# A change to a kernel

A Trainium2 kernel in Tile. Each change is traced through the code before it is run; then its result is given, and at the end why.

## The inputs

From the reference program:

~~~python
D_MODEL = 1024
BATCH = 1
SEQ = 512
DEPTH = 1
RET_HEADS = 8
RET_DK = 64
RET_DV = 128
DN_HEADS = 8
DN_DK = 128
DN_DV = 128
CHUNK = 128
SHORT_CONV = 4
FFN_CONV = 3
D_FF = 2816
ROPE_BASE = 10000.0
EPS = 1e-6
GN_EPS = 1e-5
RET_QK = RET_HEADS * RET_DK
RET_V = RET_HEADS * RET_DV
DN_QK = DN_HEADS * DN_DK
DN_V = DN_HEADS * DN_DV
SPLITS = (RET_QK, RET_QK, RET_V, RET_V, DN_QK, DN_QK, DN_V, DN_V, DN_HEADS, DN_HEADS, D_MODEL, D_MODEL)
D_IN = sum(SPLITS)
DN_CONV_CH = 2 * DN_QK + DN_V
kernel_name = "retention_gated_deltanet_convffn_hybrid"
_drawn_inputs = setup_inputs
def setup_inputs(seed: int = 0) -> dict:
    key = jax.random.key(seed)
    ks = jax.random.split(key, 20)
    f32 = jnp.float32
    nrm = lambda k, shape, s: jax.random.normal(k, shape, f32) * s
    dt = jnp.exp(jax.random.uniform(ks[6], (DEPTH, DN_HEADS), f32, np.log(1e-3), np.log(1e-1)))
    return {
        "x": jax.random.normal(ks[0], (BATCH, SEQ, D_MODEL), f32),
        "g_mix": 1.0 + nrm(ks[1], (DEPTH, D_MODEL), 0.05),
        "w_in": nrm(ks[2], (DEPTH, D_MODEL, D_IN), D_MODEL ** -0.5),
        "ret_norm_g": 1.0 + nrm(ks[3], (DEPTH, RET_V), 0.05),
        "dn_conv_w": nrm(ks[4], (DEPTH, SHORT_CONV, DN_CONV_CH), SHORT_CONV ** -0.5),
        "dn_a_log": jnp.log(jax.random.uniform(ks[5], (DEPTH, DN_HEADS), f32, 1.0, 16.0)),
        "dn_dt_bias": dt + jnp.log(-jnp.expm1(-dt)),
        "dn_norm_g": 1.0 + nrm(ks[7], (DEPTH, DN_DV), 0.05),
        "w_ret_br": nrm(ks[8], (DEPTH, RET_V, D_MODEL), RET_V ** -0.5),
        "w_dn_br": nrm(ks[9], (DEPTH, DN_V, D_MODEL), DN_V ** -0.5),
        "w_o": nrm(ks[10], (DEPTH, D_MODEL, D_MODEL), D_MODEL ** -0.5),
        "g_ffn": 1.0 + nrm(ks[11], (DEPTH, D_MODEL), 0.05),
        "w_up": nrm(ks[12], (DEPTH, D_MODEL, 2 * D_FF), D_MODEL ** -0.5),
        "ffn_conv_w": nrm(ks[13], (DEPTH, FFN_CONV, 2 * D_FF), FFN_CONV ** -0.5),
        "ffn_conv_b": nrm(ks[14], (DEPTH, 2 * D_FF), 0.01),
        "w_down": nrm(ks[15], (DEPTH, D_FF, D_MODEL), D_FF ** -0.5),
        "g_final": 1.0 + nrm(ks[16], (D_MODEL,), 0.05),
    }
def setup_inputs(seed=0):
    import zlib
    import numpy as np
    out = dict(_drawn_inputs(seed))
    spreads = {}
    factors = {'ret_norm_g': 3.634, 'dn_norm_g': 3.374, 'ffn_conv_b': 8.0}
    for name, (base, spread) in spreads.items():
        noise = np.random.default_rng([zlib.crc32(name.encode()), seed]).standard_normal(out[name].shape)
        drawn = base * np.exp(spread * noise) if base else spread * noise
        out[name] = __import__('jax').numpy.asarray(drawn.astype(out[name].dtype))
    for name, factor in factors.items():
        out[name] = (out[name] * factor).astype(out[name].dtype)
    return out
~~~

## The kernel

This version passes the check below.

~~~python
from contextlib import ExitStack
import numpy as np
import concourse.bacc as bacc
import concourse.bass as bass
import concourse.tile as tile
from concourse import bass_utils, mybir
F32 = mybir.dt.float32
F32R = mybir.dt.float32r
AF = mybir.ActivationFunctionType
ALU = mybir.AluOpType
PSUM = bass.MemoryType.PSUM
DRAM = bass.MemoryType.DRAM
P = 128
T = 512
D = 1024
NT = T // P
KT = D // P
H = 8
RDK = 64
DFF = 2816
NF = DFF // P
EPS = 1e-6
GN_EPS = 1e-5
DK_SCALE = 128 ** -0.5
RQ, RK, RV, RG, DQ, DK_, DV_, DZ, DB, GR, GD = (
    0, 512, 1024, 2048, 3072, 4096, 5120, 6144, 7168, 7184, 8208)
P_CW, P_RG, P_DG, P_FW, P_FB, P_BA, P_N = 0, 96, 104, 105, 237, 281, 409
C_ID, C_U, C_QD, C_VD, C_GC, C_RC, C_RS, C_N = 0, 128, 256, 768, 776, 780, 1036, 1292
def weight_blocks():
    b = []
    for h in range(H):
        b += [("c", "w_in", o + h * P) for o in (DK_, DQ, DV_)]
    for o in (RQ, RK, RV, RV + 512):
        b += [("r", "w_in", 2 * i, o) for i in range(4)]
    b += [("c", "w_in", DZ + c * P) for c in range(8)]
    b += [("c", "w_in", RG + c * P) for c in range(8)]
    for c in range(8):
        b += [("c", "w_in", GD + c * P), ("c", "w_in", GR + c * P),
              ("c", "w_dn_br", c * P), ("c", "w_ret_br", c * P)]
    for o in (0, 512):
        b += [("r", "w_o", 2 * i, o) for i in range(4)]
    for j in range(NF):
        b += [("c", "w_up", j * P), ("c", "w_up", DFF + j * P)]
    for o in (0, 512):
        b += [("r", "w_down", 2 * i, o) for i in range(NF // 2)]
    return b
BLOCKS = weight_blocks()
def body(nc, tc, ctx, io):
    vec, act, pe, pool, sp = nc.vector, nc.scalar, nc.tensor, nc.gpsimd, nc.sync
    const = ctx.enter_context(tc.tile_pool(name="const", bufs=1))
    heap = ctx.enter_context(tc.tile_pool(name="heap", bufs=1))
    wp = ctx.enter_context(tc.tile_pool(name="wp", bufs=1))
    mini = ctx.enter_context(tc.tile_pool(name="mini", bufs=1))
    psp = ctx.enter_context(tc.tile_pool(name="psp", bufs=8, space=PSUM))
    dram = ctx.enter_context(tc.tile_pool(name="dram", bufs=1, space=DRAM))
    mix = ExitStack()
    small = mix.enter_context(tc.tile_pool(name="small", bufs=1))
    late = []
    HEAP, HEAP2, RAWB, WB = 56, 20, 3, 4
    def S(name, dt=F32):
        return heap.tile([P, T], dt, name=name, tag="s", bufs=HEAP)
    def S2(name, dt=F32):
        return late[0].tile([P, T], dt, name=name, tag="s2", bufs=HEAP2)
    def s4(name, n=4, bufs=16):
        return mini.tile([P, n], F32, name=name, tag=f"n{n}", bufs=bufs)
    def PS(name):
        return psp.tile([P, T], F32, name=name, tag="ps")
    def v3(ap, n=4):
        return ap.rearrange("p (n f) -> p n f", n=n)
    def bc(ap, f=P):
        return ap.unsqueeze(2).to_broadcast([ap.shape[0], ap.shape[1], f])
    def ck(n, f=P):
        return slice(n * f, (n + 1) * f)
    clock = [0.0]
    tasks = []
    def spawn(gen, after=0.0):
        tasks.append([clock[0] + after, gen])
    def poll():
        for task in list(tasks):
            if task[0] <= clock[0]:
                try:
                    d = next(task[1])
                    task[0] = max(task[0], clock[0] - 1.0) + d
                except StopIteration:
                    tasks.remove(task)
    def passed(us):
        clock[0] += us
    def hold(cond):
        n = 0
        while not cond():
            passed(0.2)
            poll()
            n += 1
            assert n < 100000
    ready = {}
    traced = [0]
    def ensure(upto):
        while traced[0] <= min(upto, len(BLOCKS) - 1):
            i = traced[0]
            traced[0] += 1
            with tc.high_priority():
                raw = wp.tile([P, D], F32, name="wraw", tag="wraw", bufs=RAWB)
                sp.dma_start(raw, io["w"][i])
                hi = wp.tile([P, D], F32R, name="whi", tag="whi", bufs=WB)
                act.copy(hi, raw)
                lo = wp.tile([P, D], F32R, name="wlo", tag="wlo", bufs=WB)
                vec.tensor_tensor(lo, raw, hi.bitcast(F32), ALU.subtract)
            ready[i] = (hi, lo)
    cursor = [0]
    def take(kind):
        i = cursor[0]
        cursor[0] += 1
        assert BLOCKS[i][0] == kind
        ensure(i + WB)
        hi, lo = ready.pop(i)
        n = 8 if kind == "c" else 2
        return v3(hi, n), v3(lo, n)
    def mm3(ps, whi, wlo, xhi, xlo, start, stop):
        pe.matmul(ps, whi, xhi, start=start, stop=False)
        pe.matmul(ps, whi, xlo, start=False, stop=False)
        pe.matmul(ps, wlo, xhi, start=False, stop=stop)
    def dense_c(x, name):
        whi, wlo = take("c")
        ps = PS(name)
        for k in range(KT):
            mm3(ps, whi[:, k], wlo[:, k], x[0][k], x[1][k], k == 0, k == KT - 1)
            passed(0.65)
            poll()
        return ps
    def dense_r(pss, x, k0=0, nb=4, last=KT, done=None):
        for i in range(nb):
            whi, wlo = take("r")
            for t in range(NT):
                for kk in range(2):
                    k = k0 + 2 * i + kk
                    mm3(pss[t], x[0][k][:, ck(t)], x[1][k][:, ck(t)], whi[:, kk], wlo[:, kk],
                        k == 0, k == last - 1)
                    passed(0.65)
                if done and i == nb - 1:
                    spawn(done(t))
                poll()
    cst = const.tile([P, 256], F32, name="cst")
    cst2 = small.tile([P, C_N - 256], F32, name="cst2")
    prm = const.tile([P, P_N], F32, name="prm")
    ident = cst[:, C_ID:C_ID + P]
    umask = cst[:, C_U:C_U + P]
    ones = const.tile([P, P], F32, name="ones")
    vec.memset(ones, 1.0)
    mhalf = const.tile([P, 4], F32, name="mhalf")
    vec.memset(mhalf, -0.5)
    def rsqrt(out, ms):
        pool.tensor_tensor(out, ms, mhalf[:, :out.shape[1]], ALU.pow)
    def load_rows(src, n, S=S):
        g = [S(f"{n}{i}") for i in range(2)]
        for i in range(2):
            sp.dma_start(g[i], src[ck(i, T)].partition_broadcast(P))
        return g
    def row_scale(ssq):
        r = s4("rs", 2)
        vec.scalar_tensor_tensor(r[:, :1], ssq[:, :1], EPS, ssq[:, 1:], ALU.add, ALU.add)
        rsqrt(r[:, 1:], r[:, :1])
        return r[:, 1:]
    def half_ssq(ssq, i, half, junk):
        act.activation(junk, half, AF.Square, scale=1.0 / 32.0, accum_out=ssq[:, i:i + 1])
    def scale_rows(halves, rr, g, xs):
        for i in range(2):
            vec.scalar_tensor_tensor(xs[i], halves[i], rr, g[i], ALU.mult, ALU.mult)
    def split(dst_hi, dst_lo, src):
        act.copy(dst_hi, src)
        vec.tensor_tensor(dst_lo, src, dst_hi.bitcast(F32), ALU.subtract)
    def transpose4(src, name):
        pt = PS(name)
        for n in range(NT):
            pe.transpose(pt[:, ck(n)], src[:, ck(n)], ident)
        passed(0.43)
        return pt
    xv = io["x"].rearrange("(t p) d -> t p d", p=P)
    x_in = [[S(f"x{t}{i}") for i in range(2)] for t in range(NT)]
    for t in range(NT):
        for i in range(2):
            sp.dma_start(x_in[t][i], xv[t, :, ck(i, T)])
        if t == 0:
            gmix = load_rows(io["g_mix"], "gmix")
            sp.dma_start(cst, io["cst"][:, :256])
    sp.dma_start(prm, io["prm"])
    xs_all = []
    for t in range(NT):
        xs = [S(f"xs{t}{i}") for i in range(2)]
        ssq = s4("ssqx", 2)
        for i in range(2):
            half_ssq(ssq, i, x_in[t][i], xs[i])
        scale_rows(x_in[t], row_scale(ssq), gmix, xs)
        xs_all.append(xs)
    ensure(0)
    alog = const.tile([P, H], F32, name="alog")
    sp.dma_start(alog, io["dn_a_log"].partition_broadcast(P))
    dtb = const.tile([P, H], F32, name="dtb")
    sp.dma_start(dtb, io["dn_dt_bias"].partition_broadcast(P))
    ensure(1)
    sp.dma_start(cst2, io["cst"][:, 256:])
    ba_r = v3(prm[:, P_BA:P_BA + P], 8)
    ba_hi = const.tile([P, 8, 16], F32R, name="ba_hi")
    ba_lo = const.tile([P, 8, 16], F32R, name="ba_lo")
    split(ba_hi, ba_lo, ba_r)
    uhi = [S(f"uhi{k}", F32R) for k in range(KT)]
    ulo = [S(f"ulo{k}", F32R) for k in range(KT)]
    u = (uhi, ulo)
    for hf in range(2):
        for k2 in range(KT // 2):
            pt = PS("pt")
            for kk in range(2):
                k = 2 * k2 + kk
                for t in range(2):
                    pe.transpose(pt[:, ck(2 * kk + t)], xs_all[2 * hf + t][k // 4][:, ck(k % 4)], ident)
            for kk in range(2):
                k = 2 * k2 + kk
                split(uhi[k][:, ck(hf, 256)], ulo[k][:, ck(hf, 256)], pt[:, ck(kk, 256)])
    def t48(name):
        return const.tile([P, NT, H], F32, name=name)
    def hn(name):
        return const.tile([P, H, NT], F32, name=name)
    def flat(a):
        return a.rearrange("p h n -> p (h n)")
    beta, G, eG, egl, ekd = hn("beta"), hn("G"), hn("eG"), hn("egl"), hn("ekd")
    g_dram = dram.tile([32, P], F32, name="g_dram")
    e_dram = dram.tile([32, P], F32, name="e_dram")
    have = set()
    def decays(pba):
        ba_c = const.tile([16, T], F32, name="ba_c")
        act.copy(ba_c, pba[:16])
        yield 0.9
        pbt = PS("pbt")
        for t in range(NT):
            pe.transpose(pbt[:, ck(t, 16)], ba_c[:, ck(t)], ident[:16, :16])
        ba = const.tile([P, NT, 16], F32, name="ba")
        e = const.tile([P, NT, 16], F32, name="e")
        ea = const.tile([P, H], F32, name="ea")
        act.activation(ea, alog, AF.Exp)
        vec.tensor_copy(ba, pbt[:, :64].rearrange("p (t c) -> p t c", c=16))
        vec.tensor_tensor(ba[:, :, 8:], ba[:, :, 8:], dtb.unsqueeze(1).to_broadcast([P, NT, H]), ALU.add)
        vec.scalar_tensor_tensor(e, ba, -1.0, ba, ALU.mult, ALU.min)
        act.activation(e, e, AF.Exp)
        z, z2, pl = t48("z"), t48("z2"), t48("pl")
        ec = e[:, :, 8:]
        vec.tensor_scalar(z, ec, 2.0, None, ALU.add)
        vec.reciprocal(z, z)
        vec.tensor_tensor(z, z, ec, ALU.mult)
        vec.tensor_tensor(z2, z, z, ALU.mult)
        vec.tensor_scalar(pl, z2, 2.0 / 17.0, 2.0 / 15.0, ALU.mult, ALU.add)
        for m in (13, 11, 9, 7, 5, 3, 1):
            vec.tensor_tensor(pl, pl, z2, ALU.mult)
            vec.tensor_scalar(pl, pl, 2.0 / m, None, ALU.add)
        vec.tensor_tensor(pl, pl, z, ALU.mult)
        vec.scalar_tensor_tensor(pl, ba[:, :, 8:], 0.0, pl, ALU.max, ALU.add)
        gneg = hn("gneg")
        vec.scalar_tensor_tensor(gneg.rearrange("p h n -> p n h"), pl, -1.0,
                                 ea.unsqueeze(1).to_broadcast([P, NT, H]), ALU.mult, ALU.mult)
        num, den = t48("num"), t48("den")
        vec.scalar_tensor_tensor(num, ba[:, :, :8], 0.0, e[:, :, :8], ALU.is_ge, ALU.max)
        vec.tensor_scalar(den, e[:, :, :8], 1.0, None, ALU.add)
        vec.reciprocal(den, den)
        vec.tensor_tensor(beta.rearrange("p h n -> p n h"), num, den, ALU.mult)
        yield 6.0
        pg = PS("pg")
        pe.matmul(pg[:, :32], umask, flat(gneg), start=True, stop=True)
        pe.matmul(pg[:, 32:64], ones, flat(gneg), start=True, stop=True)
        gl = hn("gl")
        vec.tensor_copy(flat(G), pg[:, :32])
        vec.tensor_copy(flat(gl), pg[:, 32:64])
        vec.tensor_tensor(ekd, gl, G, ALU.subtract)
        act.activation(eG, G, AF.Exp)
        act.activation(egl, gl, AF.Exp)
        act.activation(ekd, ekd, AF.Exp)
        yield 1.5
        pgt = PS("pgt")
        pe.transpose(pgt[:32, :P], flat(G), ident)
        pe.transpose(pgt[:32, P:2 * P], flat(eG), ident)
        gt = const.tile([32, 2 * P], F32, name="gt")
        vec.tensor_copy(gt, pgt[:32, :2 * P])
        sp.dma_start(g_dram, gt[:, :P])
        sp.dma_start(e_dram, gt[:, P:])
        have.add("G")
    em, egb = {}, {}
    def row_of(d, h):
        return d[4 * h:4 * h + 4, :].rearrange("n f -> (n f)").partition_broadcast(P)
    def decay_tiles(hs):
        while "G" not in have:
            yield 0.3
        for h in hs:
            gb = S(f"gb{h}")
            sp.dma_start(gb, row_of(g_dram, h))
            for n in range(NT):
                vec.tensor_scalar(gb[:, ck(n)], gb[:, ck(n)], G[:, h, n:n + 1], None, ALU.subtract)
            vec.scalar_tensor_tensor(gb, gb, -1.0, gb, ALU.mult, ALU.min)
            act.activation(gb, gb, AF.Exp)
            em[h] = gb
            yield 0.0
    def conv_silu(ps, ci, name):
        w = prm[:, P_CW + 4 * ci:P_CW + 4 * ci + 4]
        acc = S(name)
        act.activation(acc, ps, AF.Identity, scale=w[:, 3:4])
        for j in (2, 1, 0):
            s = 3 - j
            vec.scalar_tensor_tensor(acc[:, s:], ps[:, :T - s], w[:, j:j + 1], acc[:, s:], ALU.mult, ALU.add)
        act.activation(acc, acc, AF.Silu)
        return acc
    GH = 4
    NS = GH * NT
    NP = 4 * NS
    tts = [small.tile([P, NT, P], F32, name=f"tt{i}") for i in range(GH)]
    tas = [small.tile([P, NT, 64], F32, name=f"ta{i}") for i in range(GH)]
    for tl in tts + tas:
        pool.memset(tl, 0.0)
    a_dram = [dram.tile([4, GH, NT, 32, 32], F32, name=f"a_dram{g}") for g in range(2)]
    x_dram = [dram.tile([4, GH, NT, 32, 32], F32, name=f"x_dram{g}") for g in range(2)]
    R32 = [ck(b, 32) for b in range(4)]
    heads = [dict(h=h, got=set()) for h in range(H)]
    def k_front(hd, ps):
        h = hd["h"]
        kT = hd["kT"] = conv_silu(ps, 8 + h, f"k{h}")
        yield 5.0
        pkk = PS("pkk")
        for n in range(NT):
            pe.matmul(pkk[:, ck(n)], kT[:, ck(n)], kT[:, ck(n)], start=True, stop=True)
        passed(0.87)
        A = hd["A"] = S(f"A{h}")
        ssk = s4("ssk")
        for n in range(NT):
            vec.scalar_tensor_tensor(A[:, ck(n)], pkk[:, ck(n)], 1.0, ident, ALU.mult, ALU.mult,
                                     accum_out=ssk[:, n:n + 1])
        vec.tensor_scalar(ssk, ssk, EPS, None, ALU.add)
        rk = s4("rk")
        rsqrt(rk, ssk)
        while h not in em:
            yield 0.3
        c1, c2, s = (mini.tile([P, 4], F32, name=n, tag=n, bufs=10) for n in ("c1", "c2", "sr"))
        vec.tensor_tensor(c1, beta[:, h], rk, ALU.mult)
        vec.tensor_tensor(s, c1, rk, ALU.mult)
        vec.scalar_tensor_tensor(c2, s, -1.0, eG[:, h], ALU.mult, ALU.mult)
        for n in range(NT):
            vec.scalar_tensor_tensor(A[:, ck(n)], pkk[:, ck(n)], s[:, n:n + 1], em[h][:, ck(n)], ALU.mult, ALU.mult)
        pool.affine_select(v3(em[h]), v3(em[h]), [[0, NT], [1, P]], ALU.is_ge, 0.0, base=0, channel_multiplier=-1)
        hd["c1"], hd["c2"] = c1, c2
        for b in range(4):
            sp.dma_start(a_dram[h // GH][b, h % GH].rearrange("n i j -> i n j"), v3(A)[R32[b], :, R32[b]])
        hd["got"].add("k")
    def q_front(hd, ps):
        h = hd["h"]
        gb = S(f"egb{h}")
        sp.dma_start(gb, row_of(e_dram, h))
        qT = hd["qT"] = conv_silu(ps, h, f"q{h}")
        yield 5.0
        pqt = transpose4(qT, "pqt")
        ssq = s4("ssqq")
        junk = S("junk")
        for n in range(NT):
            act.activation(junk[:, ck(n)], pqt[:, ck(n)], AF.Square, accum_out=ssq[:, n:n + 1])
        vec.tensor_scalar(ssq, ssq, EPS, None, ALU.add)
        rq = s4("rq")
        rsqrt(rq, ssq)
        rqs = hd["rqs"] = mini.tile([P, 4], F32, name="rqs", tag="rqs", bufs=10)
        vec.tensor_scalar(rqs, rq, DK_SCALE, None, ALU.mult)
        while "k" not in hd["got"]:
            yield 0.3
        pqk = PS("pqk")
        for n in range(NT):
            pe.matmul(pqk[:, ck(n)], hd["kT"][:, ck(n)], qT[:, ck(n)], start=True, stop=True)
        passed(0.87)
        hd["attn"] = em.pop(h)
        vec.tensor_tensor(hd["attn"], pqk, hd["attn"], ALU.mult)
        vec.tensor_tensor(qT, qT, gb, ALU.mult)
        hd["got"].add("q")
    def v_front(hd, ps):
        vT = conv_silu(ps, 16 + hd["h"], f"v{hd['h']}")
        yield 5.0
        while "k" not in hd["got"]:
            yield 0.3
        pvt = transpose4(vT, "pvt")
        hd["vtok"] = S(f"vtok{hd['h']}")
        vec.tensor_tensor(v3(hd["vtok"]), v3(pvt), bc(hd["c1"]), ALU.mult)
        hd["got"].add("v")
    def solve(g):
        group = heads[g * GH:(g + 1) * GH]
        while not all("k" in hd["got"] for hd in group):
            yield 0.3
        while g > 0 and not all("o" in hd["got"] for hd in heads[(g - 1) * GH:g * GH]):
            yield 0.3
        sa = [heap.tile([P, 32, 16], F32, name=f"sa{i}", tag="s", bufs=HEAP) for i in range(2)]
        adv = a_dram[g].rearrange("b h n i j -> (b h n) i j")
        for i in range(2):
            sp.dma_start(sa[i][:NP], adv[:, :, ck(i, 16)])
        xx = small.tile([P, 32, 32], F32, name="xx", tag="xx", bufs=1)
        tmp = small.tile([P, 32, 32], F32, name="xtmp", tag="xtmp", bufs=1)
        pool.memset(xx[:NP], 0.0)
        pool.memset(xx.rearrange("p a b -> p (a b)")[:NP, ::33], 1.0)
        yield 5.0
        for j in range(31):
            shp = [NP, j + 1, 31 - j]
            a = sa[j // 16][:NP, j + 1:, j % 16].unsqueeze(1).to_broadcast(shp)
            tv, xv_ = tmp[:NP, :j + 1, j + 1:], xx[:NP, :j + 1, j + 1:]
            vec.tensor_tensor(tv, a, xx[:NP, :j + 1, j:j + 1].to_broadcast(shp), ALU.mult)
            vec.tensor_tensor(xv_, xv_, tv, ALU.subtract)
            yield 0.6
        sp.dma_start(x_dram[g].rearrange("b h n i j -> (b h n) (i j)"), xx[:NP].rearrange("p a b -> p (a b)"))
        for i, hd in enumerate(group):
            for b in range(4):
                sp.dma_start(tts[i][R32[b], :, R32[b]], x_dram[g][b, i].rearrange("n j i -> j n i"))
        yield 5.5
        for i, hd in enumerate(group):
            spawn(solve_up(hd, i), i * 1.0)
    def solve_up(hd, i):
        tt, ta, A = tts[i], tas[i], v3(hd["A"])
        R = R32
        vec.transpose(ta[R[0], :, :32], tt[R[0], :, R[0]])
        vec.transpose(ta[R[1], :, 32:], tt[R[1], :, R[1]])
        vec.transpose(ta[R[2], :, :32], tt[R[2], :, R[2]])
        pm, pn = PS("pm0"), PS("pn0")
        for n in range(NT):
            c = ck(n, 32)
            pe.matmul(pm[:32, c], A[R[1], n, R[0]], tt[R[1], n, R[1]], start=True, stop=True)
            pe.matmul(pn[:32, c], A[R[3], n, R[2]], tt[R[3], n, R[3]], start=True, stop=True)
        passed(0.5)
        m1 = S("m1")
        vec.tensor_scalar(m1[R[0], :128], pm[:32, :128], -1.0, None, ALU.mult)
        vec.tensor_scalar(m1[R[2], :128], pn[:32, :128], -1.0, None, ALU.mult)
        yield 1.3
        pm, pn = PS("pm1"), PS("pn1")
        for n in range(NT):
            c = ck(n, 32)
            c2_ = slice(256 + n * 32, 288 + n * 32)
            pe.matmul(pm[:32, c], ta[R[0], n, :32], m1[R[0], c], start=True, stop=True)
            pe.matmul(pn[:32, c], ta[R[2], n, :32], m1[R[2], c], start=True, stop=True)
            pe.matmul(pm[:32, c2_], m1[R[0], c], ta[R[0], n, :32], start=True, stop=True)
        passed(0.7)
        act.copy(tt[R[0], :, R[1]], v3(pm[:32, :128]))
        act.copy(tt[R[2], :, R[3]], v3(pn[:32, :128]))
        act.copy(ta[R[1], :, :32], v3(pm[:32, 256:384]))
        yield 1.5
        pm = PS("pm2")
        for n in range(NT):
            pe.matmul(pm[:64, ck(n, 64)], A[64:, n, :64], tt[64:, n, 64:], start=True, stop=True)
        passed(0.45)
        vec.tensor_scalar(m1[:64, 128:384], pm[:64, :256], -1.0, None, ALU.mult)
        pkt = transpose4(hd["kT"], "pkt")
        hd["ktok"] = S(f"ktok{hd['h']}")
        vec.tensor_tensor(v3(hd["ktok"]), v3(pkt), bc(ekd[:, hd["h"]]), ALU.mult)
        yield 0.8
        pm = PS("pm3")
        for n in range(NT):
            pe.matmul(pm[:64, ck(n, 64)], ta[:64, n], m1[:64, 128 + n * 64:192 + n * 64], start=True, stop=True)
        passed(0.45)
        act.copy(tt[:64, :, 64:], v3(pm[:64, :256]))
        while not {"q", "v"} <= hd["got"]:
            yield 0.3
        yield 0.8
        yield from scan(hd, i)
    doT = {}
    def scan(hd, i):
        h = hd["h"]
        o = S(f"o{h}")
        ssqo = s4("ssqo")
        st = None
        for n in range(NT):
            c = ck(n)
            ps = v3(PS("psc"))
            R = hd["vtok"][:, c]
            if n > 0:
                pe.matmul(ps[:, 0], hd["kT"][:, c], st, start=True, stop=True)
                passed(0.22)
                R = small.tile([P, P], F32, name="R", tag="R", bufs=5)
                vec.scalar_tensor_tensor(R, ps[:, 0], hd["c2"][:, n:n + 1], hd["vtok"][:, c], ALU.mult, ALU.add)
                yield 0.6
            pe.matmul(ps[:, 1], tts[i][:, n], R, start=True, stop=True)
            passed(0.22)
            vn = small.tile([P, P], F32, name="vn", tag="vn", bufs=5)
            act.copy(vn, ps[:, 1])
            yield 0.6
            if n < NT - 1:
                pe.matmul(ps[:, 3], hd["ktok"][:, c], vn, start=True, stop=True)
            if n > 0:
                pe.matmul(ps[:, 2], hd["qT"][:, c], st, start=True, stop=False)
            pe.matmul(ps[:, 2], hd["attn"][:, c], vn, start=(n == 0), stop=True)
            passed(0.65)
            if n < NT - 1:
                sn = small.tile([P, P], F32, name="Sn", tag="Sn", bufs=8)
                if n == 0:
                    vec.tensor_copy(sn, ps[:, 3])
                else:
                    vec.scalar_tensor_tensor(sn, st, egl[:, h, n:n + 1], ps[:, 3], ALU.mult, ALU.add)
                st = sn
            act.activation(o[:, c], ps[:, 2], AF.Identity, scale=hd["rqs"][:, n:n + 1])
            junk = small.tile([P, P], F32, name="junk", tag="junk", bufs=2)
            act.activation(junk, o[:, c], AF.Square, accum_out=ssqo[:, n:n + 1])
            yield 0.6
        ms = s4("mso")
        vec.tensor_scalar(ms, ssqo, 1.0 / P, EPS, ALU.mult, ALU.add)
        r = s4("ro")
        rsqrt(r, ms)
        vec.tensor_tensor(v3(o), v3(o), bc(r), ALU.mult)
        hd["got"].add("o")
        yield 2.5
        pt = transpose4(o, "pot")
        d = S(f"doT{h}")
        act.activation(d, pt, AF.Identity, scale=prm[:, P_DG:P_DG + 1])
        doT[h] = d
        for key in ("kT", "qT", "A", "attn", "vtok", "ktok"):
            hd.pop(key)
    rc = cst2[:, C_RC - 256:C_RC].rearrange("p (t c) -> p t c", t=NT)
    rs = cst2[:, C_RS - 256:C_RS].rearrange("p (t c) -> p t c", t=NT)
    qdec = cst2[:, C_QD - 256:C_QD - 256 + T]
    vdec = cst2[:, C_VD - 256:C_VD - 248]
    gch = cst2[:, C_GC - 256:C_GC - 252]
    rqT, rkT, krot = [None] * NT, [None] * NT, [None] * NT
    rv = [[None, None] for _ in range(NT)]
    def rotary(ps, t, name):
        def hv(a):
            return a.rearrange("p (h c) -> p h c", c=64)
        x, y = S(name), S("roty")
        v, yv = hv(ps), hv(y)
        vec.tensor_tensor(hv(x), v, rc[:, t].unsqueeze(1).to_broadcast([P, 8, 64]), ALU.mult)
        vec.tensor_tensor(yv[:, :, :32], v[:, :, 32:], rs[:, t, :32].unsqueeze(1).to_broadcast([P, 8, 32]), ALU.mult)
        vec.tensor_tensor(yv[:, :, 32:], v[:, :, :32], rs[:, t, 32:].unsqueeze(1).to_broadcast([P, 8, 32]), ALU.mult)
        vec.tensor_tensor(x, x, y, ALU.add)
        return x
    def rq_front(pss):
        def done(t):
            x = rotary(pss[t], t, "qrot")
            yield 3.0
            pt = transpose4(x, "prqT")
            q = S(f"rqT{t}")
            vec.tensor_tensor(q, pt, qdec, ALU.mult)
            rqT[t] = v3(q)
        return done
    def rk_front(pss):
        def done(t):
            x = rotary(pss[t], t, f"krot{t}")
            yield 3.0
            pt = transpose4(x, "prkT")
            k = S(f"rkT{t}")
            act.copy(k, pt)
            rkT[t], krot[t] = v3(k), v3(x)
        return done
    def rv_front(c):
        def of(pss):
            def done(t):
                v = S(f"rv{t}{c}")
                vec.tensor_tensor(v3(v), v3(pss[t]), bc(vdec[:, 4 * c:4 * c + 4]), ALU.mult)
                rv[t][c] = v
                yield 0.0
            return done
        return of
    roT = {}
    states = {}
    def ret_scores(h):
        hp, e = divmod(h, 2)
        r = ck(e, 64)
        ps = PS("prs")
        for n in range(NT):
            pe.matmul(ps[:, ck(n)], rkT[n][r, hp], rqT[n][r, hp], start=True, stop=True)
        passed(0.87)
        sT = S("sT")
        vec.tensor_tensor(v3(sT), v3(ps), umask.unsqueeze(1).to_broadcast([P, NT, P]), ALU.mult)
        return sT
    def ret_state(hp):
        sts = states[hp] = [None]
        for n in range(NT - 1):
            vv = rv[n][hp // 2][:, slice((2 * hp % 4) * P, (2 * hp % 4 + 2) * P)]
            pk = PS("pkv")
            pe.matmul(pk[:, :256], krot[n][:, hp], vv, start=True, stop=True)
            passed(0.43)
            st = small.tile([P, P], F32, name="rS", tag="rS", bufs=7)
            for e in range(2):
                r = ck(e, 64)
                if n == 0:
                    vec.tensor_copy(st[r], pk[r, ck(e)])
                else:
                    vec.tensor_tensor(st[r], pk[r, ck(e)], sts[n][r], ALU.add)
            act.activation(st, st, AF.Identity, scale=gch[:, hp:hp + 1])
            sts.append(st)
            yield 0.4
    def ret_out(h, sT):
        hp, e = divmod(h, 2)
        r = ck(e, 64)
        po = PS("pro")
        st6 = small.tile([P, NT, 6], F32, name="st6", tag="st6", bufs=4)
        mv = small.tile([P, NT, 2], F32, name="mv", tag="mv", bufs=4)
        for n in range(NT):
            vv = rv[n][hp // 2][:, ck(h % 4)]
            pe.matmul(po[:, ck(n)], sT[:, ck(n)], vv, start=True, stop=(n == 0))
            if n > 0:
                pe.matmul(po[:, ck(n)], rqT[n][r, hp], states[hp][n][r], start=False, stop=True)
        passed(1.5)
        for n in range(NT):
            vec.bn_stats(st6[:, n], po[:, ck(n)])
        for n in range(NT):
            vec.bn_aggr(mv[:, n], st6[:, n])
        rr, var = s4("rgn"), s4("rvar")
        vec.tensor_scalar(var, mv[:, :, 1], GN_EPS, None, ALU.add)
        rsqrt(rr, var)
        ro = S("ro")
        for n in range(NT):
            vec.tensor_scalar(ro[:, ck(n)], po[:, ck(n)], mv[:, n, 0:1], rr[:, n:n + 1], ALU.subtract, ALU.mult)
        yield 4.0
        pt = transpose4(ro, "proT")
        d = S(f"roT{h}")
        act.activation(d, pt, AF.Identity, scale=prm[:, P_RG + h:P_RG + h + 1])
        roT[h] = d
    def ret_back():
        while any(a is None for a in (*rqT, *rkT, *(b for a in rv for b in a))):
            yield 0.3
        yield 1.0
        for hp in range(4):
            sTs = []
            for h in (2 * hp, 2 * hp + 1):
                sTs.append(ret_scores(h))
                yield 1.0
            yield from ret_state(hp)
            yield 0.5
            for h in (2 * hp, 2 * hp + 1):
                spawn(ret_out(h, sTs[h % 2]))
                yield 2.0
            yield 1.0
        for key in (rqT, rkT, krot, rv):
            key.clear()
    pba = PS("pba")
    for hf in range(2):
        for k in range(KT):
            c = ck(hf, 256)
            mm3(pba[:16, c], ba_hi[:, k], ba_lo[:, k], uhi[k][:, c], ulo[k][:, c], k == 0, k == KT - 1)
    spawn(decays(pba))
    spawn(decay_tiles(range(GH)), 10.0)
    for h, hd in enumerate(heads):
        if h == GH - 1:
            spawn(decay_tiles(range(GH, H)))
        for f, n in ((k_front, "pk"), (q_front, "pq"), (v_front, "pv")):
            ps = dense_c(u, n)
            spawn(f(hd, ps))
        if h % GH == GH - 1:
            spawn(solve(h // GH))
    for front in (rq_front, rk_front, rv_front(0), rv_front(1)):
        pss = [PS("pr") for _ in range(NT)]
        dense_r(pss, u, done=front(pss))
    spawn(ret_back())
    dd, rr_ = ([None] * 8, [None] * 8), ([None] * 8, [None] * 8)
    def gate_out(ps, c, src, x, name):
        sz = S("sz")
        act.activation(sz, ps, AF.Silu)
        while c not in src:
            yield 0.3
        vec.tensor_tensor(sz, sz, src.pop(c), ALU.mult)
        hi, lo = S(f"{name}h{c}", F32R), S(f"{name}l{c}", F32R)
        split(hi, lo, sz)
        x[0][c], x[1][c] = hi, lo
    for src, x, name in ((doT, dd, "dd"), (roT, rr_, "rr")):
        for c in range(8):
            spawn(gate_out(dense_c(u, "pz"), c, src, x, name))
    hold(lambda: not tasks)
    mix.close()
    late.append(ctx.enter_context(tc.tile_pool(name="heap2", bufs=1, reuse_waits="tile")))
    m = ([None] * 8, [None] * 8)
    def merge(c, sgs, pys):
        for sg, py in zip(sgs, pys):
            vec.tensor_tensor(sg, sg, py, ALU.mult)
        vec.tensor_tensor(sgs[0], sgs[0], sgs[1], ALU.add)
        hi, lo = S2(f"mh{c}", F32R), S2(f"ml{c}", F32R)
        split(hi, lo, sgs[0])
        m[0][c], m[1][c] = hi, lo
        yield 0.0
    for c in range(8):
        sgs, pys = [], []
        for _ in range(2):
            ps = dense_c(u, "pgate")
            sg = S2("sg")
            act.activation(sg, ps, AF.Sigmoid)
            sgs.append(sg)
        for x in (dd, rr_):
            pys.append(dense_c(x, "py"))
        spawn(merge(c, sgs, pys))
    hold(lambda: not tasks)
    gffn = load_rows(io["g_ffn"], "gffn")
    h1 = [[S(f"h1_{t}{i}") for i in range(2)] for t in range(NT)]
    for t in range(NT):
        for i in range(2):
            sp.dma_start(h1[t][i], xv[t, :, ck(i, T)])
    u2hi = [S(f"u2hi{k}", F32R) for k in range(KT)]
    u2lo = [S(f"u2lo{k}", F32R) for k in range(KT)]
    ssqs = [s4("ssq1", 2) for _ in range(NT)]
    def o_done(pss, i):
        def done(t):
            vec.tensor_tensor(h1[t][i], pss[t], h1[t][i], ALU.add)
            junk = S("junk")
            half_ssq(ssqs[t], i, h1[t][i], junk)
            if i == 0:
                return
            xs = [S("hs0"), S("hs1")]
            scale_rows(h1[t], row_scale(ssqs[t]), gffn, xs)
            yield 3.5
            for k4 in range(2):
                pt = transpose4(xs[k4], "pt")
                for kk in range(4):
                    k = 4 * k4 + kk
                    split(u2hi[k][:, ck(t)], u2lo[k][:, ck(t)], pt[:, ck(kk)])
        return done
    for i in range(2):
        pss = [PS("po") for _ in range(NT)]
        dense_r(pss, m, done=o_done(pss, i))
    hold(lambda: not tasks)
    u2 = (u2hi, u2lo)
    def ffn_conv(ps, ci):
        w = prm[:, P_FW + 3 * ci:P_FW + 3 * ci + 3]
        acc = S2("acc")
        act.activation(acc, ps, AF.Identity, scale=w[:, 2:3], bias=prm[:, P_FB + ci:P_FB + ci + 1])
        for j in (1, 0):
            s = 2 - j
            vec.scalar_tensor_tensor(acc[:, s:], ps[:, :T - s], w[:, j:j + 1], acc[:, s:], ALU.mult, ALU.add)
        return acc
    ahi, alo = [], []
    for j in range(NF):
        a = ffn_conv(dense_c(u2, "pa"), j)
        act.activation(a, a, AF.Silu)
        b = ffn_conv(dense_c(u2, "pb"), NF + j)
        vec.tensor_tensor(b, a, b, ALU.mult)
        SA = S if j < 15 else S2
        hi, lo = SA(f"ah{j}", F32R), SA(f"al{j}", F32R)
        split(hi, lo, b)
        ahi.append(hi)
        alo.append(lo)
    aa = (ahi, alo)
    gfin = load_rows(io["g_final"], "gfin")
    ov = io["out"].rearrange("(t p) d -> t p d", p=P)
    ssqf = [s4("ssqf", 2) for _ in range(NT)]
    def f_done(pss, i):
        def done(t):
            vec.tensor_tensor(h1[t][i], pss[t], h1[t][i], ALU.add)
            junk = S("junk")
            half_ssq(ssqf[t], i, h1[t][i], junk)
            if i == 0:
                return
            xs = [S("os0"), S("os1")]
            scale_rows(h1[t], row_scale(ssqf[t]), gfin, xs)
            for k in range(2):
                sp.dma_start(ov[t, :, ck(k, T)], xs[k])
            yield 0.0
        return done
    for i in range(2):
        pss = [PS("pd") for _ in range(NT)]
        dense_r(pss, aa, 0, NF // 2, NF, f_done(pss, i))
    hold(lambda: not tasks)
def constants():
    f8 = np.float64
    idx = np.arange(P, dtype=f8)
    c = np.zeros((P, C_N), np.float32)
    c[:, C_ID:C_ID + P] = np.eye(P)
    c[:, C_U:C_U + P] = idx[:, None] <= idx[None, :]
    gamma = 1.0 - 2.0 ** (-5.0 - np.arange(H, dtype=f8))
    qd = gamma[:, None] ** (idx[None, :] + 1.0) * RDK ** -0.5
    for hp in range(4):
        for e in range(2):
            c[64 * e:64 * e + 64, C_QD + hp * P:C_QD + (hp + 1) * P] = qd[2 * hp + e]
            c[64 * e:64 * e + 64, C_GC + hp] = gamma[2 * hp + e] ** P
    c[:, C_VD:C_VD + H] = gamma[None, :] ** -(idx[:, None] + 1.0)
    inv = (np.float32(10000.0) ** (-np.arange(0, RDK, 2, dtype=np.float32) / np.float32(RDK))).astype(np.float32)
    ang = (np.arange(T, dtype=np.float32)[:, None] * inv[None, :]).astype(f8)
    cos = np.concatenate([np.cos(ang)] * 2, 1).reshape(NT, P, RDK).transpose(1, 0, 2)
    sin = np.concatenate([-np.sin(ang), np.sin(ang)], 1).reshape(NT, P, RDK).transpose(1, 0, 2)
    c[:, C_RC:C_RC + 256] = cos.reshape(P, 256)
    c[:, C_RS:C_RS + 256] = sin.reshape(P, 256)
    return c
def pack_weights(ws):
    w = np.empty((len(BLOCKS), P, D), np.float32)
    for i, b in enumerate(BLOCKS):
        if b[0] == "c":
            m = ws[b[1]][:, b[2]:b[2] + P].reshape(KT, P, P)
        else:
            m = ws[b[1]][b[2] * P:(b[2] + 2) * P, b[3]:b[3] + 512].reshape(2, P, 512)
        w[i] = m.transpose(1, 0, 2).reshape(P, D)
    return w
def pack_params(dn_conv_w, ret_norm_g, dn_norm_g, ffn_conv_w, ffn_conv_b, w_in):
    p = np.empty((P, P_N), np.float32)
    p[:, P_CW:P_CW + 96] = dn_conv_w.T.reshape(24, P, 4).transpose(1, 0, 2).reshape(P, 96)
    p[:, P_RG:P_RG + 8] = ret_norm_g.reshape(8, P).T
    p[:, P_DG] = dn_norm_g
    p[:, P_FW:P_FW + 132] = ffn_conv_w.T.reshape(44, P, 3).transpose(1, 0, 2).reshape(P, 132)
    p[:, P_FB:P_FB + 44] = ffn_conv_b.reshape(44, P).T
    p[:, P_BA:P_BA + P] = w_in[:, DB:DB + 16].reshape(KT, P, 16).transpose(1, 0, 2).reshape(P, P)
    return p
def kernel(**inputs):
    a = {k: np.asarray(v) for k, v in inputs.items()}
    ws = {k: a[k][0] for k in ("w_in", "w_dn_br", "w_ret_br", "w_o", "w_up", "w_down")}
    arrays = {
        "x": np.ascontiguousarray(a["x"][0]),
        "w": pack_weights(ws),
        "prm": pack_params(a["dn_conv_w"][0], a["ret_norm_g"][0], a["dn_norm_g"][0],
                           a["ffn_conv_w"][0], a["ffn_conv_b"][0], ws["w_in"]),
        "cst": constants(),
        "g_mix": np.ascontiguousarray(a["g_mix"][0]),
        "g_ffn": np.ascontiguousarray(a["g_ffn"][0]),
        "g_final": np.ascontiguousarray(a["g_final"]),
        "dn_a_log": np.ascontiguousarray(a["dn_a_log"][0]),
        "dn_dt_bias": np.ascontiguousarray(a["dn_dt_bias"][0]),
    }
    nc = bacc.Bacc("TRN2", target_bir_lowering=False, num_devices=1)
    io = {k: nc.dram_tensor(k, v.shape, F32, kind="ExternalInput").ap() for k, v in arrays.items()}
    io["out"] = nc.dram_tensor("out", (T, D), F32, kind="ExternalOutput").ap()
    with tile.TileContext(nc) as tc:
        with ExitStack() as ctx:
            body(nc, tc, ctx, io)
    r = bass_utils.run_bass_kernel_spmd(nc, [arrays], core_ids=[0])
    return r.results[0]["out"].reshape(1, T, D)
~~~

## The check

Each version is built for the chip and then run in the instruction-level simulator with its race detector on. The run must end, and the outputs must be finite and agree with the reference within bounds. A version can fail by a data race, a semaphore race, a deadlock, NaN or inf, wrong values, a read of memory that it has not written, or a refusal by the build. The simulator fills memory that was never written with NaN and refuses most reads of bytes that still belong to an earlier tile. Tile gives a tile its slot at its first write; tiles of one tag take their slots in the order in which the code first writes them, while other ready work may be reordered; a deadlock over slots is found when the kernel is built. The race detector takes semaphore waits and drains, with what follows from them, as order. Queue order serves between TensorE's matmuls and transposes, except in the row-tile case below; on another engine it does not order a compute instruction's write after an earlier compute instruction's read, whatever the distance. It also counts as data races, when nothing orders them, two engines on one PSUM bank and 32-partition quadrant, reads included; two matmuls from different row tiles of one tiling mode into one bank and quadrant; and two Pool instructions in which different Q7 cores both read or both write the same 16 partitions, the cores being counted from each operand's start partition. A wait on an engine's compute instruction covers its earlier compute instructions. Most reads of SBUF or PSUM bytes last written under another tensor's name are refused, padding included.

## Change 1, to the kernel above

~~~diff
--- before.py
+++ after.py
@@ -98,20 +98,19 @@
         while traced[0] <= min(upto, len(BLOCKS) - 1):
             i = traced[0]
             traced[0] += 1
-            with tc.high_priority():
-                raw = wp.tile([P, D], F32, name="wraw", tag="wraw", bufs=RAWB)
-                sp.dma_start(raw, io["w"][i])
-                hi = wp.tile([P, D], F32R, name="whi", tag="whi", bufs=WB)
-                act.copy(hi, raw)
-                lo = wp.tile([P, D], F32R, name="wlo", tag="wlo", bufs=WB)
-                vec.tensor_tensor(lo, raw, hi.bitcast(F32), ALU.subtract)
+            raw = wp.tile([P, D], F32, name="wraw", tag="wraw", bufs=RAWB)
+            sp.dma_start(raw, io["w"][i])
+            hi = wp.tile([P, D], F32R, name="whi", tag="whi", bufs=WB)
+            act.copy(hi, raw)
+            lo = wp.tile([P, D], F32R, name="wlo", tag="wlo", bufs=WB)
+            vec.tensor_tensor(lo, raw, hi.bitcast(F32), ALU.subtract)
             ready[i] = (hi, lo)
     cursor = [0]
     def take(kind):
         i = cursor[0]
         cursor[0] += 1
         assert BLOCKS[i][0] == kind
-        ensure(i + WB)
+        ensure(i + WB - 1)
         hi, lo = ready.pop(i)
         n = 8 if kind == "c" else 2
         return v3(hi, n), v3(lo, n)
@@ -804,6 +803,8 @@
     io["out"] = nc.dram_tensor("out", (T, D), F32, kind="ExternalOutput").ap()
     with tile.TileContext(nc) as tc:
         with ExitStack() as ctx:
+            ET = mybir.EngineType
+            ctx.enter_context(tc.manual_schedule(engines={ET.PE,ET.Activation}))
             body(nc, tc, ctx, io)
     r = bass_utils.run_bass_kernel_spmd(nc, [arrays], core_ids=[0])
     return r.results[0]["out"].reshape(1, T, D)
~~~

### Trace

1. The diff, in order.
- `ensure`: `with tc.high_priority():` is gone. The same six lines remain, with tags `wraw` (3 slots of 4 KiB), `whi` and `wlo` (4 slots each).
- `take`: the look-ahead falls from `i + WB` to `i + WB - 1`, so from i+4 to i+3.
- `kernel`: `tc.manual_schedule(engines={ET.PE,ET.Activation})` surrounds `body`. TensorE and ScalarE then issue in code order, while VectorE, Pool and SP stay with the scheduler. No shape, index, PSUM tile or `bufs` value changes.

2. Are the weight slots still deadlock free?
- First trip: `ensure(0)` and `ensure(1)` trace blocks 0 and 1. `take` at i=0 calls `ensure(3)`, which fills slots 0 to 3.
- At i=1, block 4 takes the slot of block 0, whose 24 matmuls are already traced.
- Middle trip, i=50: block 53 takes the slot of block 49, also finished in code order.
- Last trip: `min(upto, len(BLOCKS) - 1)` caps the index.
- With i+4, the ScalarE copy would have stood in front of the matmuls of block i, which it must wait for. `ensure(i + WB - 1)` closes this.

3. `wraw` has 3 slots and 4 blocks are ahead. Its readers are `act.copy(hi, raw)` and the subtraction, both traced with the load, so no raw tile waits on later code. The matmul operands are still written by those lines under the same names, so there is no stale or unwritten read.

4. Is any order lost? The removed block sets only a priority and carries no wait. Dependency waits are still generated for every tile, and fixed issue order on two engines removes none. No race follows. The arithmetic is unchanged too, so no value moves.

5. Does code order fit the 8 PSUM slots?
- `dense_c` holds one. In the middle of a projection `dense_r` holds four.
- A scan holds one `psc` between yields, and its last read precedes its next `psc`, so four scans hold four. 4 + 4 = 8.
- `pm`, `pn`, `pkt` and `pot` come and go within one segment. A late `pm3` meets three scans and four `pr` tiles, which is 8. `pot` comes after its own scan has let go.
- This is full but closes.

6. Does code order fit the 56 slots of tag `s`? A ScalarE write that waits for a slot now stops every later ScalarE instruction. So a slot's last reader must not stand behind a blocked write.
- Group 0 scans run during head 6. `u` holds 16, and four heads of kT, qT, attn, vtok, ktok and o hold 24.
- Heads 4 and 5 hold 5 each, em[6] and em[7] 2, and the new k6 and A6 2. The sum is 54.
- The `egb6` and `q6` tiles come about as the first scan ends. This is tight, but it fits by this estimate.

7. Group 1 is spawned just before the four `dense_r` calls. Each call polls 4*4 = 16 times, and `poll` advances a task by at most one segment.
- `solve(1)` needs about 4 polls for `yield 5.0`, 32 for the `j` loop and its end, and 4 for `yield 5.5`.
- `solve_up` starts near poll 41 and the scans near polls 45 to 47. A scan has 11 yields, so the first ends near poll 56.
- The `rq` tiles are done by about poll 19 and the `rk` tiles by about 35. `rv_front(0)` writes its four at polls 45 to 48.

8. Live `s` tiles near poll 49, between first write and last reader in code order:
- `uhi` and `ulo` 16, read by the later gates.
- doT[0..3] 4, read by `gate_out`.
- rqT 4, rkT 4 and krot 4, read by `ret_back`, which needs all of `rv`.
- rv[t][0] 4.
- Group 1: kT, qT, attn, vtok, ktok and o, 6*4 = 24. A's last read is at `pm2`.

The sum is 60, against 56. The count passes 56 near poll 47, with the third rv tile and the second o. Moving the scans by a few polls does not help, because 31 polls must pass before they start and the retention tiles stay live after them.

9. What frees a slot then? The earliest last readers are the scan's `ktok` read at n=2 and its `kT` read at n=3. Both depend on later `act.copy(vn, ps[:, 1])` lines. In front of those on ScalarE stands the first write `act.activation(o[:, c], ps[:, 2], AF.Identity, ...)` of another head, which needs a slot. ScalarE waits for a slot, the slot waits for a scan matmul, and the matmul waits for a ScalarE copy behind the blocked one. That is a cycle.

10. The passing code has the same 60 tiles. With ready work free to move, later `vn` copies and scan matmuls can overtake the blocked `o` write. First writes of one tag keep their order there too, and PSUM is also full, so this count does not fully explain how that version gets through. That leaves real doubt about the count or about the builder's freedom. The change removes exactly that freedom on the two engines of the cycle.

11. Remaining places: `mybir.EngineType` has members for PE and Activation. The body of `manual_schedule` is not printed. `s2`, with 20 slots, holds 16 m tiles plus `sg` tiles and transients: at c=7 this is 14 + 2 gates, then 2 more, 18 in all. SBUF size is unchanged.

12. Weighing: the weight look-ahead is rightly adjusted, and no race, value or read fault appears. The one fault found is the slot demand of 60 on 56 while ScalarE is held to code order, which the build would report as a deadlock. The forecast is a deadlock, with moderate confidence because of step 10.

Verdict before the run: it deadlocks (chance of passing: 42 in 100).

### Result

The version deadlocked.

~~~text
DeadlockException: Deadlock detected!
Tile wraw_3545 (needed by I-3546, InstDMACopy from kernel.py::102) is waiting for a slot of tag 'wraw' (without tag= or offset=, a tile's tag is its name) of pool 'wp' (bufs=3); all of that tag's slots are held by wraw_3264, wraw_3381, wraw_3482.
Tile o7_3204 (needed by I-3234, InstActivation from kernel.py::490) is waiting for a slot of tag 's' of pool 'heap' (bufs=56); all of that tag's slots are held by doT0_2118, doT1_2125, doT2_2158, doT3_2165, gb4_952, gb5_963, gb6_974, gb7_985, k4_1206, k5_1426, k6_1989, k7_2273, krot0_2744, krot1_2758, krot2_2772, ktok4_3057, ktok5_3070, ktok6_3083, ktok7_3137, o4_3151, o5_3157, o6_3163, q4_1290, q5_1521, q6_2169, q7_2341, rkT0_2791, rkT1_2798, rkT2_2829, rkT3_2844, rqT0_2583, rqT1_2590, rqT2_2621, rqT3_2636, rv00_3175, rv10_3210, uhi0_167, uhi1_168, uhi2_169, uhi3_170, uhi4_171, uhi5_172, uhi6 [cut]
If the tiles on a line above must be live at the same time, raise bufs= for their tag or give some of them another tag.
  line 804, in kernel: with tile.TileContext(nc) as tc:
~~~

## Trying a fix

Steps 8 and 9 found it: `o7_3204` (I-3234) lacks a slot of tag `s`, all 56 being held, with `rv00_3175` and `rv10_3210` among the holders. The raw-weight wait, `wraw_3545`, likely follows: its slots' copies stand behind that write on ScalarE. Group 1 must finish before retention tiles accumulate.

~~~diff
--- before.py
+++ after.py
@@ -637,4 +637,5 @@
         if h % GH == GH - 1:
             spawn(solve(h // GH))
+    hold(lambda: not tasks)
     for front in (rq_front, rk_front, rv_front(0), rv_front(1)):
         pss = [PS("pr") for _ in range(NT)]
~~~

During the new hold, `s` carries 16 `u` tiles, 4 `doT` and 24 group 1 tiles, 44 plus transients; retention then starts at 24 and reaches 44. No pending task needs retention, so the hold ends. The next risk is `ret_back` overlapping the first gates: about 53 of 56 by recount, with `rkT` and `krot` freed soon after. No space is added, and PSUM demand falls because scans no longer meet four `pr` tiles. A miscount there is the main doubt. Chance of passing: 84 in 100.

The patched version passed the check.

The run confirms that draining group 1 before the projections closes the slot cycle under the check; it was not run on a chip. It cures the fault and keeps both engines in code order, but gives up the overlap of group 1's solve and scans with the retention projections. That is likely more order than needed: a `hold` just before `rk_front` might do, untested. The count of 53 is an estimate that passing does not prove. The "reaches 44" before the run counts `krot3`, which is free after its transpose: 24 plus 4 `rqT`, 4 `rkT`, 3 `krot` and 8 `rv` tiles is 43.

## Why change 1 failed

The check's text says that tiles of one tag are first written in code order. A slot returns only after the last use of the tile that holds it. With ScalarE also in code order, a first write on ScalarE must not wait for a reader that depends on a later ScalarE instruction. Before the change, ready ScalarE and TensorE work could likely move past the blocked write; no run shows this directly.

On a chip. The build stops while the instructions are being ordered, so no program exists and nothing reaches a chip.

The trace in hindsight. The forecast was right, and steps 8 and 9 decided it. Step 8 is false in "krot 4" and "The sum is 60": `ret_state` reads `krot[n]` for n in `range(NT - 1)`, so krot3 is free after its transpose, and the sum is 59. Steps 10 and 12 repeat the 60. Step 8's "with the third rv tile and the second o" is also off: the message shows two rv tiles and three o tiles held, the fourth o being blocked. Step 7's "A scan has 11 yields" omits `yield 2.5`, so 12. The patched version settles that both engines can stay in code order with 56 slots; how the version before the change gets through remains a guess about the scheduler.

To carry over. When a change pins an engine to code order, count the live tiles of each tag at each first write on that engine. Where they fill the slots, check that the last use of at least one of them can finish without an instruction queued behind that write.
